# A change to a kernel

A Trainium2 kernel in Tile for eight cores. Each change is traced through the code before it is run; then its result is given, and at the end why.

## The inputs

From the reference program:

~~~python
D_MODEL = 1024
BATCH = 1
SEQ = 512
DEPTH = 4
CHUNK = 64
N_META = 16
N_MIXERS = 3
N_POOL_LAYERS = (DEPTH + 2) // 3
N_DIFF_LAYERS = (DEPTH + 1) // 3
N_CONV_LAYERS = DEPTH // 3
POOL_WINDOWS = (2, 4, 8, 16)
POOL_GROUP = D_MODEL // len(POOL_WINDOWS)
DA_HEADS = 8
DA_HEAD_DIM = D_MODEL // (2 * DA_HEADS)
Q_BLOCK = 128
REL_BUCKETS = 32
REL_MAX_DIST = 128
CONV_WIDTH = 31
FFN_HIDDEN = ((8 * D_MODEL + 3 * 256 - 1) // (3 * 256)) * 256
RMS_EPS = 1e-6
LN_EPS = 1e-5
SUBLN_EPS = 1e-5
kernel_name = 'hybrid_pool_diffattn_conformer_trunk'
_drawn_inputs = setup_float32
def setup_float32(seed: int = 0) -> dict:
    key = jax.random.key(0)
    ks = jax.random.split(key, 32)
    D, F = D_MODEL, FFN_HIDDEN
    return {
        'x': _normal(ks[0], (BATCH, SEQ, D), 1.0),
        'meta_tokens': _normal(ks[1], (N_META, D), 1.0),
        'norm_mix_g': 1.0 + _normal(ks[2], (DEPTH, D), 0.05),
        'norm_ffn_g': 1.0 + _normal(ks[3], (DEPTH, D), 0.05),
        'final_norm_g': 1.0 + _normal(ks[4], (D,), 0.05),
        'rel_bias_table': _normal(ks[5], (REL_BUCKETS, DA_HEADS), 0.5),
        'pool_w': _normal(ks[6], (N_POOL_LAYERS, len(POOL_WINDOWS), POOL_GROUP, POOL_GROUP), POOL_GROUP ** -0.5),
        'pool_b': _normal(ks[7], (N_POOL_LAYERS, D), 0.02),
        'pool_scale': 0.5 + _normal(ks[8], (N_POOL_LAYERS, D), 0.05),
        'attn_w_qkv': _normal(ks[9], (N_DIFF_LAYERS, D, 3 * D), D ** -0.5),
        'attn_w_o': _normal(ks[10], (N_DIFF_LAYERS, D, D), D ** -0.5),
        'attn_lambda_q1': _normal(ks[11], (N_DIFF_LAYERS, DA_HEAD_DIM), 0.1),
        'attn_lambda_k1': _normal(ks[12], (N_DIFF_LAYERS, DA_HEAD_DIM), 0.1),
        'attn_lambda_q2': _normal(ks[13], (N_DIFF_LAYERS, DA_HEAD_DIM), 0.1),
        'attn_lambda_k2': _normal(ks[14], (N_DIFF_LAYERS, DA_HEAD_DIM), 0.1),
        'attn_subln_g': 1.0 + _normal(ks[15], (N_DIFF_LAYERS, 2 * DA_HEAD_DIM), 0.05),
        'conv_w_in': _normal(ks[16], (N_CONV_LAYERS, D, 2 * D), D ** -0.5),
        'conv_b_in': _normal(ks[17], (N_CONV_LAYERS, 2 * D), 0.02),
        'conv_dw_w': _normal(ks[18], (N_CONV_LAYERS, CONV_WIDTH, D), CONV_WIDTH ** -0.5),
        'conv_dw_b': _normal(ks[19], (N_CONV_LAYERS, D), 0.02),
        'conv_ln_g': 1.0 + _normal(ks[20], (N_CONV_LAYERS, D), 0.05),
        'conv_ln_b': _normal(ks[21], (N_CONV_LAYERS, D), 0.02),
        'conv_w_out': _normal(ks[22], (N_CONV_LAYERS, D, D), D ** -0.5),
        'conv_b_out': _normal(ks[23], (N_CONV_LAYERS, D), 0.02),
        'ffn_w_gate': _normal(ks[24], (DEPTH, D, F), D ** -0.5),
        'ffn_w_up': _normal(ks[25], (DEPTH, D, F), D ** -0.5),
        'ffn_w_down': _normal(ks[26], (DEPTH, F, D), F ** -0.5),
    }
def setup_float32(seed=0):
    import zlib
    import numpy as np
    out = dict(_drawn_inputs(seed))
    spreads = {}
    factors = {'conv_b_in': 6.062, 'conv_dw_b': 3.624, 'conv_ln_b': 6.416, 'conv_b_out': 4.35}
    for name, (base, spread) in spreads.items():
        noise = np.random.default_rng([zlib.crc32(name.encode()), seed]).standard_normal(out[name].shape)
        drawn = base * np.exp(spread * noise) if base else spread * noise
        out[name] = __import__('jax').numpy.asarray(drawn.astype(out[name].dtype))
    for name, factor in factors.items():
        out[name] = (out[name] * factor).astype(out[name].dtype)
    return out
def setup_inputs():
    return {k: jnp.asarray(v).astype(jnp.bfloat16) for k, v in setup_float32(0).items()}
~~~

## The kernel

This version passes the check below.

~~~python
import math
import numpy as np
import ml_dtypes
import concourse.bass as bass
from concourse import mybir
AF = mybir.ActivationFunctionType
OP = mybir.AluOpType
AX = mybir.AxisListType
BF = mybir.dt.bfloat16
F32 = mybir.dt.float32
I32 = mybir.dt.int32
GROUPS = [list(range(8))]
EIGHT = ("core_a", "core_b", "hbm")
D = 1024
HID = 352
HP = 384
WINS = (2, 4, 8, 16)
LAM_INIT = 0.8 - 0.6 * math.exp(-0.3)
HALO = 15
LEAD = 3.0
STREAMS = (("A", 18, 0), ("B", 16, 144), ("C", 16, 272), ("D", 16, 400))
KT = [(0, 16), (16, 128), (144, 128), (272, 128), (400, 128)]
A0, A1, A2 = 1.8766170975431378, -1.2521378448162193, 0.3755209388266804
B1, B0 = A1 / A2, A0 / A2
MAGIC = float(0x5F3759DF)
def input_shard_spec():
    return {
        "ffn_w_gate": (None, None, EIGHT),
        "ffn_w_up": (None, None, EIGHT),
        "ffn_w_down": (None, EIGHT, None),
        "rel_bias_table": (None, EIGHT),
        "conv_dw_w": (None, None, EIGHT),
        "conv_dw_b": (None, EIGHT),
        "attn_w_o": (None, EIGHT, None),
    }
def _bucket(rel):
    n = abs(rel)
    off = 16 if rel > 0 else 0
    if n < 8:
        return off + n
    edges = (8, 12, 16, 23, 32, 46, 64, 91)
    return off + 7 + sum(n >= e for e in edges)
def _pool_matrices():
    g1 = np.zeros((8, 80, 5 * 34), np.float32)
    g2 = np.zeros((62, 2, 5, 16), np.float32)
    p3 = np.zeros((8, 33, 4, 18), np.float32)
    for s in range(8):
        a = np.zeros((80, 5, 18), np.float32)
        b = np.zeros((80, 5, 16), np.float32)
        start = max(18 * s - 31, 0)
        for t in range(18):
            g = 18 * s + t
            def row(tok):
                return tok if tok < 16 else 16 + tok - 16 - start
            for w, win in enumerate(WINS):
                cnt = min(g + 1, win)
                for tok in range(g - cnt + 1, g + 1):
                    a[row(tok), w, t] += 1.0 / cnt
                    p3[s, tok - 18 * s + HALO, w, t] += 1.0 / cnt
                a[row(g), w, t] -= 1.0
                p3[s, t + HALO, w, t] -= 1.0
            a[row(g), 4, t] = 1.0
        for t in range(16):
            for w, win in enumerate(WINS):
                for k in range(win):
                    b[49 + t + HALO - k, w, t] += 1.0 / win
                b[49 + t + HALO, w, t] -= 1.0
            b[49 + t + HALO, 4, t] = 1.0
        g1[s, :, :90] = a.reshape(80, 90)
        g1[s, :, 90:] = b.reshape(80, 80)
    for i in range(2):
        for t in range(16):
            r = 31 * i + t + HALO
            for w, win in enumerate(WINS):
                for k in range(win):
                    g2[r - k, i, w, t] += 1.0 / win
                g2[r, i, w, t] -= 1.0
            g2[r, i, 4, t] = 1.0
    return g1.reshape(640, 170), g2.reshape(62, 160), p3.reshape(264, 72)
C_ID, C_J, C_ONE, C_MROW, C_NEG, C_EPS = 0, 128, 256, 384, 512, 576
C_S18, C_S16, C_G2, C_ONE2, C_W = 832, 976, 1104, 1264, 1392
def _consts():
    b16 = ml_dtypes.bfloat16
    g1, g2, p3 = _pool_matrices()
    c = np.zeros((128, C_W), np.float32)
    c[:, C_ID:C_ID + 128] = np.eye(128)
    c[:, C_J:C_J + 128] = np.eye(128)[::-1]
    c[:, C_ONE:C_ONE + 128] = 1.0 / D
    c[0, C_MROW:C_MROW + 64] = 1.0
    c[0, C_NEG:C_NEG + 64] = -1e30
    for i, eps in enumerate((1e-6, 1e-5)):
        hi = np.float32(np.float32(eps).astype(b16))
        c[0, C_EPS + 128 * i:C_EPS + 128 * i + 128] = hi
        c[1, C_EPS + 128 * i:C_EPS + 128 * i + 128] = np.float32(eps) - hi
    for d in range(8):
        c[d, C_S18 + d * 18:C_S18 + (d + 1) * 18] = 1.0
        c[d, C_S16 + d * 16:C_S16 + (d + 1) * 16] = 1.0
    c[0:62, C_G2:C_G2 + 160] = g2
    c[0:2, C_ONE2:C_ONE2 + 128] = 1.0
    oh = np.zeros((32, 656), np.float32)
    for i in range(655):
        oh[_bucket(i - 527), i] = 1.0
    return c.astype(b16), oh.astype(b16), g1.astype(b16), p3.astype(b16)
class Stream:
    pass
def kernel(tc, ins, outs):
    from contextlib import ExitStack
    with ExitStack() as es:
        _body(es, tc, tc.nc, ins, outs[0])
def _body(es, tc, nc, ins, out):
    V, S, P, T = nc.vector, nc.scalar, nc.gpsimd, nc.tensor
    const = es.enter_context(tc.sbuf_pool(name="const", bufs=1))
    wpool = es.enter_context(tc.sbuf_pool(name="weights", bufs=1))
    work = es.enter_context(tc.sbuf_pool(name="work", bufs=1))
    psum = es.enter_context(tc.psum_pool(name="psum", bufs=1))
    def mmtile(name, dtype=F32):
        return psum.tile([128, 512 if dtype == F32 else 1024], dtype, name=name, tag="mm", bufs=8)
    pid = nc.sync.partition_id()
    c_np, oh_np, g1_np, p3_np = _consts()
    c_d = nc.inline_tensor(c_np, name="cc_c")
    oh_d = nc.inline_tensor(oh_np, name="oh_c")
    g1_d = nc.inline_tensor(g1_np, name="g1_c")
    p3_d = nc.inline_tensor(p3_np, name="p3_c")
    wgu = [wpool.tile([128, 8, 2, HP], BF, name=f"wgu{l}", tag=f"wgu{l % 3}") for l in range(3)]
    wd = [wpool.tile([128, 3, D], BF, name=f"wd{l}", tag=f"wd{l % 3}") for l in range(3)]
    wqkv = wpool.tile([128, 8, 384], BF, name="wqkv")
    wo = wpool.tile([128, D], BF, name="wo")
    wcin = wpool.tile([128, 8, 256], BF, name="wcin")
    pw = [wpool.tile([128, 8, 256], BF, name=f"pw{l}") for l in range(2)]
    cst = const.tile([128, C_W], BF, name="cst")
    warm = const.tile([128, 1], F32, name="warm")
    V.memset(warm[:], 0.0)
    x2 = ins["x"][0]
    early = wpool.tile([128, 8, D], BF, name="early", tag="wcout")
    X1, X2 = early[0:80, 0, :], early[0:62, 1, :]
    nc.scalar.dma_start(out=X1[0:16, :], in_=ins["meta_tokens"][:, :])
    S.activation(warm[:], warm[:], AF.Exp)
    xs_a = nc.s_assert_within(pid * 18 - ((pid + 7) >> 3) * 18 - ((pid + 6) >> 3) * 13, 0, 95)
    G1 = const.tile([80, 170], BF, name="G1")
    vecE = const.tile([128, 128], BF, name="vecE")
    vecL = const.tile([128, 128], BF, name="vecL")
    V.memset(vecE[:], 0.0)
    V.memset(vecL[:], 0.0)
    bo8 = const.tile([8, 3, 128], BF, name="bo8")
    rows8 = "l (r p) -> (l r) p"
    nc.sync.dma_start(out=X1[16:49, :], in_=x2[bass.ds(xs_a, 33), :])
    nc.sync.dma_start(out=X1[49:80, :], in_=x2[bass.ds(pid * 16 + 113, 31), :])
    nc.scalar.dma_start(out=cst[:], in_=c_d[:, :])
    nc.sync.dma_start(out=G1[:], in_=g1_d[bass.ds(pid * 80, 80), :])
    for r0, x0 in ((0, 241), (31, 369)):
        nc.sync.dma_start(out=X2[r0:r0 + 31, :], in_=x2[bass.ds(pid * 16 + x0, 31), :])
    nc.sync.dma_start(out=vecE[0:32, :], in_=ins["norm_mix_g"][:, :].rearrange(rows8, p=128))
    nc.sync.dma_start(out=vecE[32:64, :], in_=ins["norm_ffn_g"][:, :].rearrange(rows8, p=128))
    nc.sync.dma_start(out=vecE[64:72, :], in_=ins["final_norm_g"][:].rearrange("(r p) -> r p", p=128))
    nc.sync.dma_start(out=vecE[72:88, :], in_=ins["pool_scale"][:, :].rearrange(rows8, p=128))
    nc.sync.dma_start(out=pw[0][:], in_=ins["pool_w"][0].rearrange("g (k p) d -> p (g k) d", p=128))
    nc.sync.dma_start(out=bo8[:, 0:2, :], in_=ins["pool_b"][:, :].rearrange("l (r p) -> r l p", p=128))
    def ffn_loads(l):
        g = lambda: ins["ffn_w_gate"][l].rearrange("(c p) n -> p c n", p=128)
        u = lambda: ins["ffn_w_up"][l].rearrange("(c p) n -> p c n", p=128)
        d = ins["ffn_w_down"][l]
        yield wgu[l][:, :, 0, 0:HID], g()
        yield wgu[l][:, :, 1, 0:HID], u()
        yield wd[l][:, 0:2, :], d[0:256, :].rearrange("(c p) n -> p c n", p=128)
        yield wd[l][0:96, 2, :], d[256:352, :]
    for l in range(3):
        P.memset(wgu[l][:, :, :, HID:HP], 0.0)
        P.memset(wd[l][96:128, 2, :], 0.0)
    for o, i in ffn_loads(0):
        nc.sync.dma_start(out=o, in_=i)
    for i in range(3):
        nc.sync.dma_start(
            out=wqkv[:, :, 128 * i:128 * i + 128],
            in_=ins["attn_w_qkv"][0][:, bass.ds(pid * 128 + 1024 * i, 128)].rearrange("(c p) n -> p c n", p=128))
    oh = const.tile([32, 656], BF, name="oh")
    nc.sync.dma_start(out=oh[:], in_=oh_d[:, :])
    tab = const.tile([32, 1], BF, name="tab")
    nc.sync.dma_start(out=tab[:], in_=ins["rel_bias_table"][:, :])
    lamv = const.tile([128, 4, 64], BF, name="lamv")
    P3A = const.tile([33, 72], BF, name="P3A")
    def later_loads():
        yield [(lamv[:, i, :], ins["attn_lambda_" + nm][:, :].partition_broadcast(128))
               for i, nm in enumerate(("q1", "k1", "q2", "k2"))]
        yield [(wo[:], ins["attn_w_o"][0]), (vecL[48:49, :], ins["attn_subln_g"][:, :]),
               (vecL[0:8, :], ins["conv_ln_g"][:, :].rearrange(rows8, p=128)),
               (vecL[8:16, :], ins["conv_ln_b"][:, :].rearrange(rows8, p=128)),
               (vecL[16:47, :], ins["conv_dw_w"][0]),
               (vecL[47:48, :], ins["conv_dw_b"][:, :])]
        yield [(bo8[:, 2, :], ins["conv_b_out"][0].rearrange("(r p) -> r p", p=128)),
               (vecL[49:50, :], ins["conv_b_in"][:, bass.ds(pid * 128, 128)]),
               (vecL[50:51, :], ins["conv_b_in"][:, bass.ds(pid * 128 + 1024, 128)])]
        late["vec"] = True
        for x in ffn_loads(1):
            yield [x]
        for i in range(2):
            yield [(wcin[:, :, 128 * i:128 * i + 128],
                    ins["conv_w_in"][0][:, bass.ds(pid * 128 + 1024 * i, 128)].rearrange("(c p) n -> p c n", p=128))]
        wcout = wpool.tile([128, 8, D], BF, name="wcout", tag="wcout")
        late["wcout"] = wcout
        for c in range(0, 8, 2):
            yield [(wcout[:, c:c + 2, :], ins["conv_w_out"][0][128 * c:128 * c + 256, :].rearrange("(c p) n -> p c n", p=128))]
        for x in ffn_loads(2):
            yield [x]
        wgu.append(wpool.tile([128, 8, 2, HP], BF, name="wgu3", tag="wgu0"))
        wd.append(wpool.tile([128, 3, D], BF, name="wd3", tag="wd0"))
        V.memset(wgu[3][:, :, :, HID:HP], 0.0)
        V.memset(wd[3][96:128, 2, :], 0.0)
        yield [(pw[1][:], ins["pool_w"][1].rearrange("g (k p) d -> p (g k) d", p=128)), (P3A[:], p3_d[bass.ds(pid * 33, 33), :])]
        for x in ffn_loads(3):
            yield [x]
    late = {}
    loads = later_loads()
    def pump(ap):
        for k, (o, i) in enumerate(next(loads, [])):
            if k == 0:
                first = o
                while len(first.shape) > 2:
                    first = first[:, 0]
                V.tensor_copy(out=first[0:1, 0:1], in_=ap)
            nc.sync.dma_start(out=o, in_=i)
    ident = cst[:, C_ID:C_ID + 128]
    J = cst[:, C_J:C_J + 128]
    ones = cst[:, C_ONE:C_ONE + 128]
    def rsq(v, shape, tag):
        p, n = shape
        t = [work.tile([128, n], F32, name=f"r{i}_" + tag, tag=f"r{i}_" + tag, bufs=1)[:p, :] for i in range(3)]
        y0, a, b = t
        V.tensor_scalar(out=y0.bitcast(I32), in0=v.bitcast(I32), scalar1=-0.5, scalar2=MAGIC, op0=OP.mult, op1=OP.add)
        V.tensor_tensor(out=a, in0=v, in1=y0, op=OP.mult)
        V.tensor_tensor(out=b, in0=a, in1=y0, op=OP.mult)
        V.scalar_tensor_tensor(out=a, in0=b, scalar=B1, in1=b, op0=OP.add, op1=OP.mult)
        V.scalar_tensor_tensor(out=b, in0=a, scalar=B0, in1=y0, op0=OP.add, op1=OP.mult)
        return b
    gT = const.tile([128, 88], F32, name="gT")
    gL = const.tile([128, 51], F32, name="gL")
    extra = const.tile([128, 8], F32, name="extra")
    lam_neg = const.tile([128, 1], F32, name="lam_neg")
    diag = const.tile([128, 31, 128], BF, name="diag")
    H = const.tile([128, 528], BF, name="H")
    def setup_early():
        tp = mmtile("tpv", BF)
        T.transpose(tp[:, 0:128], vecE[:], ident)
        V.tensor_scalar(out=gT[:, 0:72], in0=tp[:, 0:72], scalar1=A2, scalar2=None, op0=OP.mult)
        V.tensor_copy(out=gT[:, 72:88], in_=tp[:, 72:88])
    def setup_bias():
        gv = const.tile([1, 656], BF, name="gv")
        for a, b in ((0, 512), (512, 656)):
            ps = mmtile("gvps")
            T.matmul(ps[0:1, 0:b - a], tab[:], oh[:, a:b], start=True, stop=True)
            V.tensor_copy(out=gv[:, a:b], in_=ps[0:1, 0:b - a])
        gd = nc.dram_tensor("bias_line", [656], BF)
        nc.sync.dma_start(out=gd[:].unsqueeze(0), in_=gv[:])
        nc.sync.dma_start(out=H[:], in_=bass.AP(gd, 0, [[1, 128], [1, 528]]))
    def setup_late():
        tp = mmtile("tpv", BF)
        T.transpose(tp[:, 0:128], vecL[:], ident)
        V.tensor_copy(out=gL[:], in_=tp[:, 0:51])
        V.tensor_scalar(out=gL[:, 0:8], in0=gL[:, 0:8], scalar1=A2, scalar2=None, op0=OP.mult)
        V.tensor_scalar(out=gL[:, 16:47], in0=gL[:, 16:47], scalar1=0.5, scalar2=None, op0=OP.mult)
        V.tensor_scalar(out=extra[:, 0:1], in0=gL[:, 48:49], scalar1=(1.0 - LAM_INIT) * A2, scalar2=None, op0=OP.mult)
        V.tensor_scalar(out=extra[:, 1:2], in0=gL[:, 50:51], scalar1=0.5, scalar2=None, op0=OP.mult)
        pr = const.tile([128, 2, 64], F32, name="lam_pr")
        sm = const.tile([128, 2], F32, name="lam_sm")
        lv = lamv[:].rearrange("p (a b) d -> p a b d", b=2)
        V.tensor_tensor(out=pr[:], in0=lv[:, :, 0, :], in1=lv[:, :, 1, :], op=OP.mult)
        V.tensor_reduce(out=sm[:], in_=pr[:], axis=AX.X, op=OP.add)
        S.activation(sm[:], sm[:], AF.Exp)
        V.tensor_tensor(out=lam_neg[:], in0=sm[:, 1:2], in1=sm[:, 0:1], op=OP.subtract)
        V.tensor_scalar(out=lam_neg[:], in0=lam_neg[:], scalar1=-LAM_INIT, scalar2=None, op0=OP.add)
    diag_done = [-1]
    def setup_diag(k):
        for j in range(diag_done[0], min(31, diag_done[0] + k)):
            V.tensor_scalar(out=diag[:, j, :], in0=ident, scalar1=gL[:, 16 + j:17 + j], scalar2=None, op0=OP.mult)
            diag_done[0] = j + 1
    streams = []
    for i, (nm, n, t0) in enumerate(STREAMS):
        st = Stream()
        st.i, st.nm, st.n, st.N, st.t0 = i, nm, n, 8 * n, t0
        st.h = const.tile([128, 8 * n], F32, name="h" + nm)
        st.prev = streams[-1] if streams else None
        st.marks = set()
        st.sel = cst[0:8, C_S18:C_S18 + 144] if n == 18 else cst[0:8, C_S16:C_S16 + 128]
        streams.append(st)
    kT = const.tile([128, 528], BF, name="kT")
    Vt = const.tile([128, 5, 128], BF, name="Vt")
    uT = const.tile([128, 30 + 528], BF, name="uT")
    flip = [0]
    def evac(dst, src, scale=None):
        flip[0] ^= 1
        if flip[0]:
            if scale is None:
                S.copy(dst, src)
            else:
                S.mul(dst, src, scale)
        elif scale is None:
            V.tensor_copy(out=dst, in_=src)
        else:
            V.tensor_scalar(out=dst, in0=src, scalar1=scale, scalar2=None, op0=OP.mult)
    def exchange(st, dst, src, gather):
        with tc.collective(replica_groups=GROUPS, shared_outs=[dst], sems=1, stream=st.nm) as cc:
            (recv,) = cc.sems
            if gather:
                inc = cc.remote_dma_broadcast_einops(dst, src, remote_sem=recv,
                                                      repeat="R p f -> S p R f" if gather is True else gather)
            else:
                inc = cc.remote_dma_broadcast_einops(dst, src, remote_sem=recv, rearrange="R p S f -> S p R f")
            cc.wait_inc(recv, inc, acquire=[dst])
    def bcast(cols, n):
        return cols.unsqueeze(2).to_broadcast([128, 8, n])
    def norm(st, gcol, out_ap=None):
        n, N, nm = st.n, st.N, st.nm
        sq = work.tile([128, N], BF, name="sq" + nm, tag="sq" + nm)
        S.activation(sq[:], st.h[:], AF.Square)
        hg = work.tile([128, 8, n], F32, name="hg" + nm, tag="hg" + nm)
        V.tensor_tensor(out=hg[:], in0=st.h[:].rearrange("p (d t) -> p d t", t=n), in1=bcast(gT[:, gcol:gcol + 8], n),
                        op=OP.mult)
        yield 0.0, 0.6
        ss = mmtile("ss")
        T.matmul(ss[:, :n], cst[0:2, C_EPS:C_EPS + 128], cst[0:2, C_ONE2:C_ONE2 + n], start=True, stop=False)
        for d in range(8):
            T.matmul(ss[:, :n], ones, sq[:, d * n:(d + 1) * n], start=False, stop=(d == 7))
        rs = rsq(ss[:, :n], (128, n), nm)
        if out_ap is None:
            xt = work.tile([128, 8, n], BF, name="xs" + nm, tag="xs" + nm)
            out_ap = xt[:]
        V.tensor_tensor(out=out_ap, in0=hg[:], in1=rs.unsqueeze(1).to_broadcast([128, 8, n]), op=OP.mult)
        st.xs = out_ap
        if "ffn0" in st.marks:
            pump(out_ap[0:1, 0, 0:1])
    def norm_gather(st, gcol):
        yield from norm(st, gcol)
        xa = work.tile([128, 8, st.N], BF, name="xa" + st.nm, tag="xa" + st.nm)
        exchange(st, xa[:], st.xs.rearrange("p d t -> p (d t)"), True)
        st.xa = xa[:].rearrange("p r (d t) -> p r d t", t=st.n)
        yield 0.3, 3.6
    def add_h(st, acc):
        V.tensor_tensor(out=st.h[:], in0=st.h[:], in1=acc[:, :st.N], op=OP.add)
    def reduce_into_h(st):
        acc = mmtile("acc")
        for r in range(8):
            T.matmul(acc[:, :st.N], ident, st.rv[:, r, :], start=(r == 0), stop=(r == 7))
        add_h(st, acc)
    def scatter_partials(st, lhs_list, rhs_list, scale):
        n, N, nm = st.n, st.N, st.nm
        snd = work.tile([128, 8, N], BF, name="snd" + nm, tag="snd" + nm)
        sv = snd[:].rearrange("p s (d t) -> p d s t", t=n)
        per = 512 // N
        K = len(rhs_list)
        for d0 in range(0, 8, per):
            nd = min(per, 8 - d0)
            p_ = mmtile("dn")
            for d in range(nd):
                for m in range(K):
                    T.matmul(p_[:, d * N:(d + 1) * N], lhs_list(m, d0 + d), rhs_list[m], start=(m == 0), stop=(m == K - 1))
            evac(sv[:, d0:d0 + nd, :, :], p_[:, :nd * N].rearrange("p (d s t) -> p d s t", d=nd, t=n), scale)
        rcv = work.tile([128, 8, N], BF, name="rcv" + nm, tag="rcv" + nm)
        exchange(st, rcv[:], snd[:], False)
        st.rv = rcv
    def ffn(st, l):
        n, N, nm, xa = st.n, st.N, st.nm, st.xa
        g_, u_ = mmtile("g"), mmtile("u")
        for half, p_ in enumerate((g_, u_)):
            for m in range(3):
                for d in range(8):
                    T.matmul(p_[:, m * N:(m + 1) * N], wgu[l][:, d, half, m * 128:(m + 1) * 128], xa[:, :, d, :],
                             start=(d == 0), stop=(d == 7))
        hid = work.tile([128, 3 * N], BF, name="hid" + nm, tag="hid" + nm)
        th = work.tile([128, 3 * N], F32, name="th" + nm, tag="th" + nm)
        if l < 2:
            S.activation(th[:], g_[:, :3 * N], AF.Tanh, scale=0.5)
            V.scalar_tensor_tensor(out=th[:], in0=th[:], scalar=1.0, in1=g_[:, :3 * N], op0=OP.add, op1=OP.mult)
        else:
            S.activation(th[:], g_[:, :3 * N], AF.Silu)
        V.tensor_tensor(out=hid[:], in0=th[:], in1=u_[:, :3 * N], op=OP.mult)
        pump(hid[0:1, 0:1])
        yield 3.3, 1.6
        scatter_partials(st, lambda m, d: wd[l][:, m, d * 128:(d + 1) * 128],
                         [hid[:, m * N:(m + 1) * N] for m in range(3)], 0.5 if l < 2 else None)
        yield 1.7, 2.8
        reduce_into_h(st)
        yield 0.6, 0.4
    def pool0_norm(g, X, K, PM, W):
        junk = early[0:80, 3 + g, :]
        ssq = work.tile([80, 1], F32, name=f"ssq0{g}")
        S.activation(junk[:K], X, AF.Square, scale=1.0 / 32.0, accum_out=ssq[:K])
        V.tensor_scalar(out=ssq[:K], in0=ssq[:K], scalar1=1e-6, scalar2=None, op0=OP.add)
        rs = rsq(ssq[:K], (K, 1), f"p{g}")
        pm = work.tile([80, 170], BF, name=f"pm{g}")
        V.tensor_scalar(out=pm[:K, :W], in0=PM, scalar1=rs, scalar2=None, op0=OP.mult)
        return pm[:K, :W]
    def pool0(st):
        n, N, nm = st.n, st.N, st.nm
        g, c0 = st.i // 2, (0, 90, 0, 80)[st.i]
        X, PM = (X1, G1) if g == 0 else (X2, cst[0:62, C_G2:C_G2 + 160])
        PS = pms[g]
        pp, acc = mmtile("pp"), mmtile("acc")
        for d in range(8):
            T.matmul(acc[:, d * n:(d + 1) * n], X[:, d * 128:(d + 1) * 128], PM[:, c0 + 4 * n:c0 + 5 * n], start=True, stop=True)
        V.tensor_copy(out=st.h[:], in_=acc[:, :N])
        for d in range(8):
            w = c0 + (d // 2) * n
            T.matmul(pp[:, d * n:(d + 1) * n], X[:, d * 128:(d + 1) * 128], PS[:, w:w + n], start=True, stop=True)
        pl = work.tile([128, 8, n], BF, name="pl" + nm)
        V.tensor_tensor(out=pl[:], in0=pp[:, :N].rearrange("p (d t) -> p d t", t=n), in1=bcast(gT[:, 0:8], n), op=OP.mult)
        yield 0.5, 0.5
        mix = mmtile("mix")
        T.matmul(mix[:, :N], bo8[:, 0, :], st.sel, start=True, stop=False)
        for d in range(8):
            g = d // 2
            for k in range(2):
                T.matmul(mix[:, d * n:(d + 1) * n], pw[0][:, 2 * g + k, (d % 2) * 128:(d % 2) * 128 + 128],
                         pl[:, 2 * g + k, :], start=False, stop=(d == 7 and k == 1))
        add_scaled(st, mix, 72)
        yield 0.5, 0.8
    def add_scaled(st, mix, col):
        t = work.tile([128, 8, st.n], F32, name="ms" + st.nm, tag="hg" + st.nm)
        V.tensor_tensor(out=t[:], in0=mix[:, :st.N].rearrange("p (d t) -> p d t", t=st.n), in1=bcast(gT[:, col:col + 8], st.n),
                        op=OP.mult)
        V.tensor_tensor(out=st.h[:], in0=st.h[:], in1=t[:].rearrange("p d t -> p (d t)"), op=OP.add)
    def qkv(st):
        n, N, t0, nm, xa = st.n, st.N, st.t0, st.nm, st.xa
        st.qT = work.tile([128, N], BF, name="qT" + nm)
        p_ = mmtile("qkv")
        for i in range(3):
            for d in range(8):
                T.matmul(p_[:, i * N:(i + 1) * N], wqkv[:, d, 128 * i:128 * i + 128], xa[:, :, d, :],
                         start=(d == 0), stop=(d == 7))
        vT = work.tile([128, N], BF, name="vT" + nm)
        S.copy(vT[:], p_[:, 2 * N:3 * N])
        V.tensor_copy(out=kT[:, t0:t0 + N], in_=p_[:, N:2 * N])
        S.mul(st.qT[:], p_[:, :N], 0.125)
        st.vT = vT
        st.marks.add("qkv")
        yield 1.7, 0.6
    def attend(st):
        n, N, t0, nm = st.n, st.N, st.t0, st.nm
        tiles = KT[:2] if st.i == 0 else [KT[st.i + 1]]
        nt = len(tiles)
        ssq = work.tile([128, nt], F32, name="ssq" + nm)
        state = []
        for ti, (q0, qn) in enumerate(tiles):
            nk = q0 + qn
            segs = [(0, nk)] if nk <= 512 else [(0, 272), (272, nk)]
            sc = []
            for c in range(2):
                pss = []
                for si, (s0, s1) in enumerate(segs):
                    L = s1 - s0
                    ps = mmtile("sc")[:, 0:L]
                    T.matmul(ps[:qn], st.qT[64 * c:64 * c + 64, q0 - t0:q0 - t0 + qn],
                             kT[64 * c:64 * c + 64, s0:s1], start=True, stop=False)
                    m0 = max(s0, nk - 64)
                    masked = qn == 128 and s1 > m0
                    T.matmul(ps[:qn], J[:, :qn], H[:, 400 - q0 + s0:400 - q0 + s1], start=False, stop=not masked)
                    if masked:
                        T.matmul(ps[:qn, m0 - s0:L], cst[0:1, C_MROW:C_MROW + qn], cst[0:1, C_NEG:C_NEG + s1 - m0],
                                 start=False, stop=True)
                    pss.append(ps)
                sc.append(pss)
            Pc, rc = [], []
            for c in range(2):
                nm_ = work.tile([128, 3], F32, name="negm", tag="negm", bufs=8)
                for si in range(len(segs)):
                    V.tensor_reduce(out=nm_[:qn, si:si + 1], in_=sc[c][si][:qn], axis=AX.X, op=OP.max, negate=True)
                nmax = nm_[:qn, 0:1]
                if len(segs) == 2:
                    V.tensor_tensor(out=nm_[:qn, 2:3], in0=nm_[:qn, 0:1], in1=nm_[:qn, 1:2], op=OP.min)
                    nmax = nm_[:qn, 2:3]
                pr = work.tile([128, 528], BF, name="prob", tag="prob", bufs=8)
                sm = work.tile([128, 4], F32, name="sums", tag="sums", bufs=8)
                for si, (s0, s1) in enumerate(segs):
                    S.activation(pr[:qn, s0:s1], sc[c][si][:qn], AF.Exp, bias=nmax, accum_out=sm[:qn, si:si + 1])
                Pc.append(pr)
                rc.append(sm)
            for c in range(2):
                sm = rc[c]
                tot = sm[:qn, 0:1]
                if len(segs) == 2:
                    V.tensor_tensor(out=sm[:qn, 2:3], in0=sm[:qn, 0:1], in1=sm[:qn, 1:2], op=OP.add)
                    tot = sm[:qn, 2:3]
                rr = sm[:qn, 3:4]
                V.reciprocal(out=rr, in_=tot)
                dg = work.tile([128, 128], BF, name="dg", tag="dg", bufs=8)
                if c == 0:
                    V.tensor_scalar(out=dg[:qn, :qn], in0=ident[:qn, :qn], scalar1=rr, scalar2=None, op0=OP.mult)
                else:
                    V.tensor_scalar(out=dg[:qn, :qn], in0=ident[:qn, :qn], scalar1=rr, scalar2=lam_neg[:qn],
                                    op0=OP.mult, op1=OP.mult)
                rc[c] = dg
            state.append((q0, qn, nk, Pc, rc))
        for ki, (k0, kn) in enumerate(KT):
            if t0 <= k0 < t0 + N:
                tp = mmtile("tpk", BF)
                T.transpose(tp[:kn, 0:128], st.vT[:, k0 - t0:k0 - t0 + kn], ident)
                V.tensor_copy(out=Vt[:kn, ki, :], in_=tp[:kn, 0:128])
        yield 0.6 + 0.25 * st.i, 2.2
        wTs = []
        for ti, (q0, qn, nk, Pc, rc) in enumerate(state):
            kts = [(ki, k0, kn) for ki, (k0, kn) in enumerate(KT) if k0 < nk]
            wT = work.tile([128, 5, 128], BF, name="wT", tag="wT", bufs=4)
            big = mmtile("wtb") if len(kts) > 1 else None
            tgt = mmtile("wt0")
            for ki, k0, kn in kts:
                dst = tgt[:kn, 0:qn] if ki == 0 else big[:kn, (ki - 1) * 128:(ki - 1) * 128 + qn]
                for c in range(2):
                    T.matmul(dst, Pc[c][:qn, k0:k0 + kn], rc[c][:qn, :qn], start=(c == 0), stop=(c == 1))
                if ki == 0:
                    V.tensor_copy(out=wT[:kn, 0, :qn], in_=dst)
            if big is not None:
                nb = len(kts) - 1
                evac(wT[:, 1:1 + nb, :].rearrange("p a b -> p (a b)"), big[:, :nb * 128])
            wTs.append((wT, kts))
        yield 0.3 + 0.15 * st.i, 0.7
        opss = []
        for ti, (q0, qn, nk, Pc, rc) in enumerate(state):
            wT, kts = wTs[ti]
            ops = mmtile("ops")
            for i, (ki, k0, kn) in enumerate(kts):
                T.matmul(ops[:qn, :128], wT[:kn, ki, :qn], Vt[:kn, ki, :], start=(i == 0), stop=(i == len(kts) - 1))
            jk = work.tile([128, 128], BF, name="jk", tag="jk", bufs=2)
            S.activation(jk[:qn], ops[:qn, :128], AF.Square, scale=128.0 ** -0.5, accum_out=ssq[:qn, ti:ti + 1])
            ob = work.tile([128, 128], F32, name="ob", tag="ob", bufs=5)
            V.tensor_copy(out=ob[:qn], in_=ops[:qn, :128])
            opss.append(ob)
        ons = []
        for ti, (q0, qn, nk, Pc, rc) in enumerate(state):
            v1 = ssq[:qn, ti:ti + 1]
            V.tensor_scalar(out=v1, in0=v1, scalar1=1e-5, scalar2=None, op0=OP.add)
            rs = rsq(v1, (qn, 1), f"o{nm}{ti}")
            on = work.tile([128, 128], BF, name="on", tag="on", bufs=5)
            V.tensor_scalar(out=on[:qn], in0=opss[ti][:qn], scalar1=rs, scalar2=None, op0=OP.mult)
            ons.append(on)
        yield 0.3, 2.4
        oT = work.tile([128, N], BF, name="oT" + nm)
        tp = mmtile("tpo", BF)
        for ti, (q0, qn, nk, Pc, rc) in enumerate(state):
            T.transpose(tp[:, q0 - t0:q0 - t0 + qn], ons[ti][:qn, :], ident[:qn, :qn])
        S.mul(oT[:], tp[:, :N], extra[:, 0:1])
        yield 0.1, 0.4
        scatter_partials(st, lambda m, d: wo[:, d * 128:(d + 1) * 128], [oT[:]], None)
        yield 0.6, 3.3
        reduce_into_h(st)
        yield 0.6, 0.4
    def conv(st):
        n, N, t0, nm, xa = st.n, st.N, st.t0, st.nm, st.xa
        if t0 == 0:
            V.memset(uT[:, 0:30], 0.0)
        p_ = mmtile("cag")
        for i in (1, 0):
            for d in range(8):
                T.matmul(p_[:, i * N:(i + 1) * N], wcin[:, d, 128 * i:128 * i + 128], xa[:, :, d, :],
                         start=(d == 0), stop=(d == 7))
        th = work.tile([128, N], F32, name="cth" + nm, tag="f0" + nm)
        ab = work.tile([128, N], F32, name="cab" + nm, tag="f1" + nm)
        S.activation(th[:], p_[:, N:2 * N], AF.Tanh, bias=extra[:, 1:2], scale=0.5)
        S.activation(ab[:], p_[:, 0:N], AF.Identity, bias=gL[:, 49:50])
        V.scalar_tensor_tensor(out=uT[:, 30 + t0:30 + t0 + N], in0=th[:], scalar=1.0, in1=ab[:], op0=OP.add, op1=OP.mult)
        st.marks.add("conv")
        yield 1.1, 1.2
        dw = mmtile("dw")
        for j in range(31):
            T.matmul(dw[:, :N], diag[:, j, :], uT[:, t0 + j:t0 + j + N], start=(j == 0), stop=(j == 30))
        snd = work.tile([128, 8, n], BF, name="csnd" + nm)
        S.activation(snd[:].rearrange("p s t -> p (s t)"), dw[:, :N], AF.Identity, bias=gL[:, 47:48])
        rcv = work.tile([128, 8, n], BF, name="crcv" + nm)
        exchange(st, rcv[:], snd[:], False)
        yield 2.1, 2.3
        mu = mmtile("mu")
        for r in range(8):
            T.matmul(mu[:, :n], ones, rcv[:, r, :], start=(r == 0), stop=(r == 7))
        xc = work.tile([128, 8, n], F32, name="xc" + nm, tag="f0" + nm)
        V.tensor_tensor(out=xc[:], in0=rcv[:], in1=mu[:, :n].unsqueeze(1).to_broadcast([128, 8, n]), op=OP.subtract)
        sq = work.tile([128, 8, n], BF, name="csq" + nm, tag="sq" + nm)
        S.activation(sq[:], xc[:], AF.Square)
        V.tensor_tensor(out=xc[:], in0=xc[:], in1=bcast(gL[:, 0:8], n), op=OP.mult)
        yield 0.3, 0.9
        vr = mmtile("vr")
        T.matmul(vr[:, :n], cst[0:2, C_EPS + 128:C_EPS + 256], cst[0:2, C_ONE2:C_ONE2 + n], start=True, stop=False)
        for r in range(8):
            T.matmul(vr[:, :n], ones, sq[:, r, :], start=False, stop=(r == 7))
        rs = rsq(vr[:, :n], (128, n), nm)
        V.tensor_tensor(out=xc[:], in0=xc[:], in1=rs.unsqueeze(1).to_broadcast([128, 8, n]), op=OP.mult)
        V.tensor_tensor(out=xc[:], in0=xc[:], in1=bcast(gL[:, 8:16], n), op=OP.add)
        z = work.tile([128, 8, n], BF, name="lz" + nm)
        S.activation(z[:], xc[:], AF.Silu)
        yield 0.3, 2.6
        acc = mmtile("acc")
        T.matmul(acc[:, :N], bo8[:, 2, :], st.sel, start=True, stop=False)
        for d in range(8):
            for r in range(8):
                T.matmul(acc[:, d * n:(d + 1) * n], late["wcout"][:, r, d * 128:(d + 1) * 128], z[:, r, :],
                         start=False, stop=(d == 7 and r == 7))
        add_h(st, acc)
        yield 1.7, 0.4
    def pool3(st):
        n, N, nm = st.n, st.N, st.nm
        yh = work.tile([128, 8, HALO + n], BF, name="yh" + nm)
        yield from norm(st, 24, yh[:, :, HALO:])
        hs = work.tile([128, 8, HALO], BF, name="hs" + nm)
        V.tensor_copy(out=hs[:], in_=yh[:, :, n:n + HALO])
        hr = work.tile([128, 9, 8 * HALO], BF, name="hr" + nm)
        st.hr = hr
        exchange(st, hr[:, 1:9, :], hs[:].rearrange("p d t -> p (d t)"), True)
        if st.prev is None:
            V.memset(hr[:, 0, :], 0.0)
        st.marks.add("halo")
        yield 0.3, 4.6
        if st.prev is not None:
            V.tensor_copy(out=hr[:, 0, :], in_=st.prev.hr[:, 8, :])
        K = HALO + n
        PM = P3A if st.i == 0 else cst[0:31, C_G2:C_G2 + 80]
        dpid = nc.vector.partition_id()
        V.tensor_copy(out=yh[:, :, 0:HALO].unsqueeze(1),
                      in_=hr[:, bass.ds(dpid, 1), :].rearrange("p o (d t) -> p o d t", t=HALO))
        yield 0.0, 0.6
        z = work.tile([128, D], BF, name="z3" + nm, tag="snd" + nm)
        for b in range(2):
            zp = mmtile("zp")
            for g in range(2):
                for k in range(2):
                    c = 2 * (2 * b + g) + k
                    T.matmul(zp[:K, 256 * g:256 * g + 256], yh[:, c, :], pw[1][:, c, :], start=(k == 0), stop=(k == 1))
            evac(z[:K, 512 * b:512 * b + 512], zp[:K, :512])
        yield 1.1, 0.7
        mix = mmtile("mix")
        T.matmul(mix[:, :N], bo8[:, 1, :], st.sel, start=True, stop=False)
        for d in range(8):
            w = d // 2
            T.matmul(mix[:, d * n:(d + 1) * n], z[:K, d * 128:(d + 1) * 128], PM[:K, w * n:(w + 1) * n],
                     start=False, stop=(d == 7))
        add_scaled(st, mix, 80)
        yield 0.3, 0.8
    def finish(st):
        n, N, nm = st.n, st.N, st.nm
        yield from norm(st, 64)
        yield 0.3, 2.0
        tp = mmtile("tpf", BF)
        for d in range(8):
            T.transpose(tp[:n, d * 128:(d + 1) * 128], st.xs[:, d, :], ident)
        fs = work.tile([n, D], BF, name="fs" + nm, tag="snd" + nm)
        S.copy(fs[:, 0:512], tp[:n, 0:512])
        V.tensor_copy(out=fs[:, 512:1024], in_=tp[:n, 512:1024])
        o2 = out[0]
        if st.i == 0:
            fr = wpool.tile([n, 8, D], BF, name="fr" + nm, tag="wcout")
            exchange(st, fr[:], fs[:], True)
            nc.sync.dma_start(out=o2[0:2, :], in_=fr[16:18, 0, :])
            nc.sync.dma_start(out=o2[2:128, :].rearrange("(r t) d -> t r d", t=n), in_=fr[:, 1:8, :])
        else:
            fr = work.tile([N, D], BF, name="fr" + nm, tag="rcv" + nm)
            exchange(st, fr[:], fs[:], "R p f -> S (R p) f")
            nc.sync.dma_start(out=o2[st.t0 - 16:st.t0 - 16 + N, :], in_=fr[:])
        yield 0.6, 1.0
    def program(st):
        yield from pool0(st)
        yield from norm_gather(st, 32)
        for l in range(4):
            yield from ffn(st, l)
            st.marks.add(f"ffn{l}")
            if l == 0:
                yield from norm_gather(st, 8)
                yield from qkv(st)
                yield "qkv"
                yield from attend(st)
            elif l == 1:
                yield from norm_gather(st, 16)
                yield "conv"
                yield from conv(st)
            elif l == 2:
                yield "halo"
                yield from pool3(st)
            if l < 3:
                yield from norm_gather(st, 32 + 8 * (l + 1))
        yield from finish(st)
    setup_early()
    pms = [pool0_norm(0, X1, 80, G1[:], 170), pool0_norm(1, X2, 62, cst[0:62, C_G2:C_G2 + 160], 160)]
    progs = {st.i: program(st) for st in streams}
    ready = {st.i: 0.1 * st.i for st in streams}
    done = {st.i: 0.0 for st in streams}
    gate = {}
    now = 0.0
    nstep = 0
    while progs:
        ok = [i for i in progs if i not in gate or i == 0 or gate[i] in streams[i - 1].marks]
        base = min(done[k] for k in progs)
        i = min(ok, key=lambda k: (max(ready[k], now), done[k] - base > LEAD, k))
        try:
            with nc.named_scope(f'S{nstep}_{streams[i].nm}'):
                r = next(progs[i], None)
            if r is None:
                raise StopIteration
            g_ = progs[i].gi_yieldfrom
            print('STEP',nstep,streams[i].nm,round(now,2),round(ready[i],2),str(r).replace(' ',''),g_.__name__ if g_ else '-', g_.gi_frame.f_lineno if g_ else 0)
        except StopIteration:
            del progs[i]
            continue
        if isinstance(r, str):
            gate[i] = r
            continue
        gate.pop(i, None)
        now = max(now, ready[i]) + r[0]
        done[i] += r[0]
        ready[i] = now + r[1]
        nstep += 1
        if nstep == 12:
            setup_bias()
        if "vec" in late and diag_done[0] == -1:
            diag_done[0] = 0
            setup_late()
        elif 0 <= diag_done[0] < 31:
            setup_diag(2)
~~~

## The check

Each version is built for the chip and then run in the instruction-level simulator with its race detector on. The run must end, and the outputs must be finite and agree with the reference within bounds. A version can fail by a data race, a semaphore race, a deadlock, NaN or inf, wrong values, a read of memory that it has not written, or a refusal by the build. The simulator fills memory that was never written with NaN and refuses most reads of bytes that still belong to an earlier tile. Tile gives a tile its slot at its first write; tiles of one tag take their slots in the order in which the code first writes them, while other ready work may be reordered; a deadlock over slots is found when the kernel is built.

## Change 1, to the kernel above

~~~diff
--- before.py
+++ after.py
@@ -159,26 +159,27 @@
         g = lambda: ins["ffn_w_gate"][l].rearrange("(c p) n -> p c n", p=128)
         u = lambda: ins["ffn_w_up"][l].rearrange("(c p) n -> p c n", p=128)
         d = ins["ffn_w_down"][l]
-        yield wgu[l][:, :, 0, 0:HID], g()
-        yield wgu[l][:, :, 1, 0:HID], u()
-        yield wd[l][:, 0:2, :], d[0:256, :].rearrange("(c p) n -> p c n", p=128)
+        for c in range(0, 8, 4):
+            yield wgu[l][:, c:c + 4, 0, 0:HID], g()[:, c:c + 4, :]
+            yield wgu[l][:, c:c + 4, 1, 0:HID], u()[:, c:c + 4, :]
+        yield wd[l][:, 0, :], d[0:128, :]
+        yield wd[l][:, 1, :], d[128:256, :]
         yield wd[l][0:96, 2, :], d[256:352, :]
     for l in range(3):
         P.memset(wgu[l][:, :, :, HID:HP], 0.0)
         P.memset(wd[l][96:128, 2, :], 0.0)
     for o, i in ffn_loads(0):
         nc.sync.dma_start(out=o, in_=i)
-    for i in range(3):
-        nc.sync.dma_start(
-            out=wqkv[:, :, 128 * i:128 * i + 128],
-            in_=ins["attn_w_qkv"][0][:, bass.ds(pid * 128 + 1024 * i, 128)].rearrange("(c p) n -> p c n", p=128))
     oh = const.tile([32, 656], BF, name="oh")
-    nc.sync.dma_start(out=oh[:], in_=oh_d[:, :])
     tab = const.tile([32, 1], BF, name="tab")
-    nc.sync.dma_start(out=tab[:], in_=ins["rel_bias_table"][:, :])
     lamv = const.tile([128, 4, 64], BF, name="lamv")
     P3A = const.tile([33, 72], BF, name="P3A")
     def later_loads():
+        for i in range(3):
+            yield [(wqkv[:, :, 128 * i:128 * i + 128],
+                    ins["attn_w_qkv"][0][:, bass.ds(pid * 128 + 1024 * i, 128)].rearrange("(c p) n -> p c n", p=128))]
+        yield [(oh[:], oh_d[:, :]), (tab[:], ins["rel_bias_table"][:, :])]
+        late["bias"] = True
         yield [(lamv[:, i, :], ins["attn_lambda_" + nm][:, :].partition_broadcast(128))
                for i, nm in enumerate(("q1", "k1", "q2", "k2"))]
         yield [(wo[:], ins["attn_w_o"][0]), (vecL[48:49, :], ins["attn_subln_g"][:, :]),
@@ -197,8 +198,8 @@
                     ins["conv_w_in"][0][:, bass.ds(pid * 128 + 1024 * i, 128)].rearrange("(c p) n -> p c n", p=128))]
         wcout = wpool.tile([128, 8, D], BF, name="wcout", tag="wcout")
         late["wcout"] = wcout
-        for c in range(0, 8, 2):
-            yield [(wcout[:, c:c + 2, :], ins["conv_w_out"][0][128 * c:128 * c + 256, :].rearrange("(c p) n -> p c n", p=128))]
+        for c in range(8):
+            yield [(wcout[:, c, :], ins["conv_w_out"][0][128 * c:128 * c + 128, :])]
         for x in ffn_loads(2):
             yield [x]
         wgu.append(wpool.tile([128, 8, 2, HP], BF, name="wgu3", tag="wgu0"))
@@ -209,8 +210,10 @@
         for x in ffn_loads(3):
             yield [x]
     late = {}
+    npump = [0]
     loads = later_loads()
     def pump(ap):
+        npump[0] += 1
         for k, (o, i) in enumerate(next(loads, [])):
             if k == 0:
                 first = o
@@ -325,7 +328,7 @@
             out_ap = xt[:]
         V.tensor_tensor(out=out_ap, in0=hg[:], in1=rs.unsqueeze(1).to_broadcast([128, 8, n]), op=OP.mult)
         st.xs = out_ap
-        if "ffn0" in st.marks:
+        if npump[0] or st.i == 3:
             pump(out_ap[0:1, 0, 0:1])
     def norm_gather(st, gcol):
         yield from norm(st, gcol)
@@ -662,6 +665,7 @@
                 yield from qkv(st)
                 yield "qkv"
                 yield from attend(st)
+                st.marks.add("attn")
             elif l == 1:
                 yield from norm_gather(st, 16)
                 yield "conv"
@@ -702,10 +706,10 @@
         done[i] += r[0]
         ready[i] = now + r[1]
         nstep += 1
-        if nstep == 12:
+        if late.pop("bias", False):
             setup_bias()
         if "vec" in late and diag_done[0] == -1:
             diag_done[0] = 0
             setup_late()
-        elif 0 <= diag_done[0] < 31:
+        elif 0 <= diag_done[0] < 31 and "attn" in streams[2].marks:
             setup_diag(2)
~~~

### Trace

1. The diff, in order.
 - `ffn_loads` now yields seven pieces instead of four: `wgu` as c 0:4 gate, c 0:4 up, c 4:8 gate, c 4:8 up, then `wd` chunks 0, 1 and 2 (rows 0:96).
 - The `wqkv`, `oh` and `tab` loads move from the prologue into `later_loads`, with `late["bias"] = True` after them.
 - The `wcout` load is cut into eight pieces.
 - `npump` is added. The pump inside `norm` now runs under `npump[0] or st.i == 3`.
 - The mark "attn" is added; `setup_bias` is triggered by `late.pop("bias", False)`.
 - `setup_diag(2)` also waits for "attn" on stream C.

2. Legality of the pieces. `g()[:, c:c + 4, :]` is [128, 4, 352] against the same destination shape. `wd[l][:, 0, :]` is [128, 1024] against `d[0:128, :]`. Pieces 0:128, 128:256 and 256:352 cover all 352 rows, and rows 96:128 of chunk 2 are zeroed by memset. In `pump`, `first` is reduced to two dimensions and one element is copied by VectorE from SBUF to SBUF. Shapes close.

3. Which pump call issues which load:
 - 1 to 3: `wqkv`. 4: `oh` and `tab`. 5: sets "bias", then `lamv`. 6: `wo` and most of `vecL`. 7: `bo8` and `conv_b_in`.
 - 8: sets "vec", then `wgu[1]` piece one; 9, 10, 11: the other three pieces. 12, 13, 14: `wd[1]` chunks 0, 1, 2.
 A load must be emitted before its reader, because a reader traced earlier has no such write to depend on. The trip order is fixed by the Python scheduler, so it can be run by hand.

4. First trips, written as stream, ending `now`, next ready time. A pool 0.5/1.0, B 1.0/1.5, A 1.5/2.3, B 2.0/2.8, C 2.5/3.0, A norm 2.5/3.1, D 3.0/3.5, B norm 3.0/3.6, C 3.5/4.3, A gather 3.8/7.4, B gather 4.1/7.7, D 4.6/5.4, C norm 4.6/5.2, C gather 5.5/9.1, D norm 5.5/6.1, D gather 6.4/10.0. A, B and C gather with `npump[0]` at 0, so none pumps. D gives pump 1. The first ffn steps run A 10.7, B 14.0, C 17.3, D 20.6: pumps 2, 3, 4, 5. At 14.0 A has 4.6 done against base 1.3, over `LEAD`, hence C goes next.

5. Is the bias line in time? Pump 5 at D's ffn sets "bias", and `setup_bias()` runs in that trip. `H` is first read in `attend` of A, much later. `oh` and `tab` came with pump 4. Closed.

6. Middle trips. A, B, C run the second ffn step to 22.3, 24.0, 25.7; A third 26.3; D second 28.0; A norm 28.0; B third 28.6; A gather 28.9 (pump 6); C third 29.5; B norm, C norm; B gather 30.4 (pump 7); C gather 30.8 (pump 8, "vec", `setup_late`); D third 31.4; D norm 31.8; D gather 32.7 (pump 9). A's qkv follows at 34.4, so `wqkv` and `lam_neg` are in place. Closed.

7. Attention trips hold no pump. A qkv 34.4, B qkv 36.1, A attend 36.7, B attend 37.55, C qkv 39.25, A 39.55, D qkv 41.25, A 41.55, B 42.0, C 43.1, B 43.4, D 44.75, A 44.85, A scatter 45.85, B 45.95, C 46.55, B scatter 47.15, D 47.9, C 48.2, D 48.9, A reduce 49.75, A norm 50.15, B reduce 51.05, A gather 51.35 (pump 10), C 51.45, B norm 51.45, D 51.55, C scatter 52.45 (ready 55.75), B gather 52.75 (pump 11), D scatter 53.35 (ready 56.65).

8. A enters `ffn(st, 1)` at 54.95. Its matmuls read all of `wgu[1]`. Pumps 8 to 11 have just issued the four pieces, so this read closes with nothing spare. Its own `pump(hid[0:1, 0:1])` is number 12, `wd[1]` chunk 0. `now` is 58.25, A ready 59.85, A done 15.0. B is picked next: 61.55, pump 13, `wd[1]` chunk 1, done 15.4.

9. Does another pump precede A's second ffn step? At 61.55 the base is C's 11.6 and A's lead is 3.4, over `LEAD`, so C goes: its attention reduce, no pump, 62.15, done 12.2, ready 62.55. The base is now D's 12.0 and A's lead is nominally 3.0, a floating-point boundary. If A counts as within the lead, it runs at once. If not, D runs its attention reduce, no pump, 62.75, done 12.6, and the base becomes 12.2. A's lead is then 2.8 and A wins the tie with C by index. Were C taken first, it would run only the first part of `norm`, before the `yield 0.0, 0.6`, with no pump either. On each branch A's step comes before pump 14.

10. That step is `scatter_partials(st, lambda m, d: wd[l][:, m, d * 128:(d + 1) * 128], ...)` with m in 0, 1, 2. At m = 2 it loads `wd[1][:, 2, ...]` on 128 partitions. The writers of that chunk so far are `P.memset(wd[l][96:128, 2, :], 0.0)` for rows 96:128 only. Rows 0:96 are written by item 14, which C's or D's next gather will emit later. `wd1` has its own tag, so no earlier tile supplied the bytes. In the code before the change a whole ffn layer took four pumps and these loads began at pump 4, so the matter did not arise.

11. Remaining places. `setup_diag(2)` needs 16 trips from C's mark to A's depthwise matmuls, another tight count, but it lies after step 10. The `wcout` pieces and `wgu[2]` also come later. The exchanges keep their semaphores and streams.

12. Forecast: A's second layer-1 ffn step reads 96 rows of `wd[1]` chunk 2 before any load of them has been emitted. This follows from the fixed trip order on every schedule. A read of never-written memory is expected first; the NaN in later sums would only follow from it.

Verdict before the run: it reads memory that it has not written, or goes out of bounds (chance of passing: 5 in 100).

### Result

The version read memory that it had not written, or went out of bounds.

~~~text
concourse.bass_interp.WorkerFailure: Worker process crashed during simulation: 1 (exit code 1), 2 (exit code 1), 3 (exit code 1), 4 (exit code 1), 5 (exit code 1), 6 (exit code 1), 7 (exit code 1), 8 (exit code 1)
Worker 1 raised RuntimeError: Attempt to read data for sbuf tensor wd1_112 (id: 10) accessed memory that's partially uninitialized
(The other workers' errors are in this exception's `raised`, and on stderr.)
~~~

## Trying a fix

Step 10 found this: worker 1 names `wd1_112`, whose chunk 2 awaits item 14 when only 13 pumps have run. Readers need their item counts guaranteed, also for `wcin` (16), `wcout` (24), layer 2 (31), `pw[1]` (32), layer 3 (39), and `diag` needs all 31 blocks.

~~~diff
--- before.py
+++ after.py
@@ -213,4 +213,7 @@
     npump = [0]
     loads = later_loads()
+    def need(k, ap):
+        while npump[0] < k:
+            pump(ap)
     def pump(ap):
         npump[0] += 1
@@ -362,4 +365,5 @@
     def ffn(st, l):
         n, N, nm, xa = st.n, st.N, st.nm, st.xa
+        need((0, 14, 31, 39)[l], st.xs[0:1, 0, 0:1])
         g_, u_ = mmtile("g"), mmtile("u")
         for half, p_ in enumerate((g_, u_)):
@@ -549,4 +553,5 @@
         if t0 == 0:
             V.memset(uT[:, 0:30], 0.0)
+        need(16, st.xs[0:1, 0, 0:1])
         p_ = mmtile("cag")
         for i in (1, 0):
@@ -561,4 +566,5 @@
         st.marks.add("conv")
         yield 1.1, 1.2
+        setup_diag(31)
         dw = mmtile("dw")
         for j in range(31):
@@ -589,4 +595,5 @@
         yield 0.3, 2.6
         acc = mmtile("acc")
+        need(24, st.xs[0:1, 0, 0:1])
         T.matmul(acc[:, :N], bo8[:, 2, :], st.sel, start=True, stop=False)
         for d in range(8):
@@ -617,4 +624,5 @@
                       in_=hr[:, bass.ds(dpid, 1), :].rearrange("p o (d t) -> p o d t", t=HALO))
         yield 0.0, 0.6
+        need(32, st.xs[0:1, 0, 0:1])
         z = work.tile([128, D], BF, name="z3" + nm, tag="snd" + nm)
         for b in range(2):
~~~

A's layer-1 ffn now emits items 12 to 14 before its first matmul, so chunk 2 has its writer; every later reader has the same guarantee. The trips do not depend on the pump count, so exchanges keep their order. No tile is added. The risk is a wrong item total, or an earlier first write of `wcout` or `wgu3` in a shared slot, but the readers of `early` and `wgu[0]` are traced by then. Chance of passing: 86 in 100.

The patched version passed the check.

The pass confirms that the count guards close the fault: this cures it, whatever the trip order, for the guarded readers; it was not run on a chip. It gives up spreading the groups where `need` bunches them. Only layer 1's guard answers a read the check refused; the others, with `setup_diag(31)`, are not proven needed. The guarantee does not reach every reader: `qkv`'s read of `wqkv` and `attend`'s reads of `H`, `lam_neg`, `extra` and `wo` still rest on the pump count, since layer 0's `need` asks for 0 items, and `setup_bias` and `setup_late` run only after the trip whose pump sets their flag.

## Why change 1 failed

A load protects a reader only if it is traced first; this comes from the code's trace order and the run. Before the change a layer's FFN loads were four groups and the last of layer 1 was group 7, with 12 calls made before A's second layer-1 step, so the margin was five calls. A chip would multiply by whatever SBUF held: harm (not run).

The trace in hindsight. Step 10 decided it, resting on the counts in steps 3 to 9, which hold when recounted, on each branch of the 3.0 boundary. The result settles step 10's read, and step 8's claim that `wgu[1]` just made it agrees with the tensor named. Step 11's tight `setup_diag(2)` count was not settled: the patched version calls `setup_diag(31)` before the depthwise matmuls and so no longer rests on it.

To carry over. When loads are issued one group per call from a queue and a change adds or splits groups, recount the calls made before each consumer is traced against the index of the last group that consumer reads.
